# A change to a kernel

A Trainium2 kernel in raw Bass. Each change is traced through the code before it is run; then its result is given, and at the end why.

## The inputs

From the reference program:

~~~python
D_MODEL = 2048
BATCH = 1
SEQ = 1024
DEPTH = 1
DEC_BATCH = 1
DEC_SEQ = 64
PAST_LEN = 512
CHUNK = 64
HEAD_DIM = 64
N_HEADS_A = D_MODEL // (2 * HEAD_DIM)
N_KV_A = 2
G_A = N_HEADS_A // N_KV_A
WINDOW = 128
WINDOW_CHUNKS = WINDOW // CHUNK
N_HEADS_B = D_MODEL // (2 * HEAD_DIM)
N_KV_B = 2
G_B = N_HEADS_B // N_KV_B
N_IDX_HEADS = 8
IDX_DIM = 64
TOPK_MAX = 256
QUERY_BLOCK = 128
NUM_BUCKETS = 32
MAX_DISTANCE = 128
WIDTH_A = N_HEADS_A * HEAD_DIM
WIDTH_B = N_HEADS_B * HEAD_DIM
D_MIX = WIDTH_A + WIDTH_B
IN_SIZES = (WIDTH_A, N_KV_A * HEAD_DIM, N_KV_A * HEAD_DIM, WIDTH_A,
            WIDTH_B, N_KV_B * HEAD_DIM, N_KV_B * HEAD_DIM, WIDTH_B,
            N_IDX_HEADS * IDX_DIM, IDX_DIM, N_IDX_HEADS)
N_IN = sum(IN_SIZES)
ALPHA = (2.0 * DEPTH) ** 0.25
BETA = (8.0 * DEPTH) ** -0.25
LN_EPS = 1e-5
kernel_name = "hymba_swa_sink_dsa_streaming_step"
_drawn_inputs = setup_inputs
def setup_inputs(seed: int = 0) -> dict:
    key = jax.random.key(seed)
    ks = jax.random.split(key, 17)
    f32 = jnp.float32
    n = jax.random.normal
    win = min(WINDOW, PAST_LEN)
    return {
        'x_prompt': n(ks[0], (BATCH, SEQ, D_MODEL), f32),
        'x_sample': n(ks[1], (DEC_BATCH, DEC_SEQ, D_MODEL), f32),
        'cache_a_k': n(ks[2], (DEPTH, DEC_BATCH, win, N_KV_A, HEAD_DIM), f32),
        'cache_a_v': n(ks[3], (DEPTH, DEC_BATCH, win, N_KV_A, HEAD_DIM), f32),
        'cache_b_k': n(ks[4], (DEPTH, DEC_BATCH, PAST_LEN, N_KV_B, HEAD_DIM), f32),
        'cache_b_v': n(ks[5], (DEPTH, DEC_BATCH, PAST_LEN, N_KV_B, HEAD_DIM), f32),
        'cache_b_kidx': n(ks[6], (DEPTH, DEC_BATCH, PAST_LEN, IDX_DIM), f32),
        'c_prompt': n(ks[7], (BATCH, D_MODEL), f32),
        'c_sample': n(ks[8], (DEC_BATCH, D_MODEL), f32),
        'w_in': n(ks[9], (DEPTH, D_MODEL, N_IN), f32) * D_MODEL ** -0.5,
        'w_out': n(ks[10], (DEPTH, D_MIX, D_MODEL), f32) * (D_MIX ** -0.5 * BETA),
        'sink_a': 0.5 * n(ks[11], (DEPTH, N_HEADS_A), f32),
        'w_ada': n(ks[12], (DEPTH, D_MODEL, 3 * D_MODEL), f32) * (0.5 * D_MODEL ** -0.5),
        'b_ada': 0.02 * n(ks[13], (DEPTH, 3 * D_MODEL), f32),
        'ln_g': 1.0 + 0.02 * n(ks[14], (DEPTH, D_MODEL), f32),
        'ln_b': 0.02 * n(ks[15], (DEPTH, D_MODEL), f32),
        'rel_bias': 0.2 * n(ks[16], (NUM_BUCKETS, N_HEADS_A + N_HEADS_B), f32),
    }
def setup_inputs(seed=0):
    import zlib
    import numpy as np
    out = dict(_drawn_inputs(seed))
    spreads = {}
    factors = {'cache_a_k': 8.0,
     'cache_a_v': 8.0,
     'cache_b_k': 7.13,
     'cache_b_v': 5.862,
     'cache_b_kidx': 6.795,
     'sink_a': 58.73,
     'ln_g': 7.732,
     'ln_b': 7.648,
     'rel_bias': 8.0}
    for name, (base, spread) in spreads.items():
        noise = np.random.default_rng([zlib.crc32(name.encode()), seed]).standard_normal(out[name].shape)
        drawn = base * np.exp(spread * noise) if base else spread * noise
        out[name] = __import__('jax').numpy.asarray(drawn.astype(out[name].dtype))
    for name, factor in factors.items():
        out[name] = (out[name] * factor).astype(out[name].dtype)
    return out
~~~

## The kernel

This version passes the check below. Parts that the changes do not touch are left out, as marked.

~~~python
from contextlib import ExitStack
import concourse.bass as bass
from concourse import mybir
F32 = mybir.dt.float32
F32R = mybir.dt.float32r
BF16 = mybir.dt.bfloat16
ALU = mybir.AluOpType
ACT = mybir.ActivationFunctionType
AX_X = mybir.AxisListType.X
ds = bass.ds
P = 128
D = 2048
KT = D // P
PROMPT, SAMPLE = 1024, 64
TOK = PROMPT + SAMPLE
NTILE = PROMPT // P + 1
PAST = 512
WIN = 128
HD = 64
CHUNK = 64
IDX_HEADS = 8
TOPK_P, TOPK_S = 256, (PAST + SAMPLE) // 4
ALPHA = 2.0 ** 0.25
EPS = 1e-5
MASKED = -1e30
TAKEN = -3e38
QA, KA, VA, GA, QB, KB, VB, GB, QI, KI, N_IN = 0, 1024, 1152, 1280, 2304, 3328, 3456, 3584, 4608, 5120, 5192
TCH = [(0, 364), (364, 728), (728, 1088)]
WCH = 4
RAW, SPLIT = 4, 2
Y_GROUPS = [range(0, 5), range(5, NTILE)]
Y_BANKS = [[(0, 1), (2, 3), (4,)], [(5, 6), (7,), (8,)]]
YC = 256
YN = D // YC
YK = 2
YG = KT // YK
REL0, NREL = -255, 384
def tile_rows(t):
    return P if t < NTILE - 1 else SAMPLE
def idx_keys(t):
    return P * (t + 1) if t < NTILE - 1 else PAST + SAMPLE
IDX_TILES = list(range(2, NTILE))
SC_OFF, at = {}, 0
# ... lines 44 to 46 left out
SC_COLS = at
MK_OFF, at = {}, 0
# ... lines 49 to 51 left out
MK_COLS = at
IDX_PIECES = [(t, k, min(k + 512, idx_keys(t))) for t in IDX_TILES for k in range(0, idx_keys(t), 512)]
class Count:
    def __init__(self, ctx, nc, name, credit=0):
        self.sem, self.credit = ctx.enter_context(nc.semaphore(name)), credit
    def at(self, n):
        return n + self.credit
class Group:
    def __init__(self, name):
        self.a = name == "a"
        self.cache = WIN if self.a else PAST
        self.keys = PROMPT + self.cache + SAMPLE
        self.blocks = self.keys // P + 1
        self.s_slots = 3 if self.a else 2
        self.p_slots = 6 if self.a else 3
        self.t_lag, self.v_lag = (4, 5) if self.a else (3, 3)
        self.gate_lag = self.v_lag + 2 if self.a else 6
        self.pt_slots = 2
        self.units = [(pp, t, h) for pp in range(2) for t in range(NTILE) for h in range(2)]
        self.pieces = []
        for u, (_, t, _) in enumerate(self.units):
            b = self.block_list(t)
            cut = [b] if self.a else ([b[:4], b[4:]] if len(b) > 4 else [b])
            self.pieces += [(u, c) for c in cut]
    def span(self, t):
        if t == NTILE - 1:
            return PROMPT, self.keys
        return (max(0, P * (t - 1)) if self.a else 0), P * (t + 1)
    def block_list(self, t):
        lo, hi = self.span(t)
        return list(range(lo // P, (hi + P - 1) // P))
    def block_rows(self, b):
        return CHUNK if b == self.blocks - 1 else P
    def near(self, t):
        lo, hi = self.span(t)
        if t == NTILE - 1:
            return hi - lo - 192, hi - lo, 0, 192
        n = min(256, hi - lo)
        return hi - lo - n, hi - lo, 256 - n, 256
def program(nc, io, outs, upto=4):
    ctx = ExitStack()
    with ctx:
        build(nc, ctx, io, outs, upto)
def build(nc, ctx, io, outs, upto):
    def sb(name, shape, dt=F32, where=ctx):
        return where.enter_context(nc.sbuf_tensor(name, shape, dt))
    def sem(name):
        return ctx.enter_context(nc.semaphore(name))
    counts = []
    def count(name, credit=0):
        counts.append(Count(ctx, nc, name, credit))
        return counts[-1]
    lines_d = nc.dram_tensor("bias_lines", (2, 16, NREL), F32, kind="Internal").ap()
    tabs_d = nc.dram_tensor("bias_tables", (32, P, 256), F32, kind="Internal").ap()
    z_d = nc.dram_tensor("z_transposed", (4, 1024, TOK), F32, kind="Internal").ap()
    kta_d = nc.dram_tensor("keys_a_transposed", (P, PROMPT + WIN + SAMPLE), F32, kind="Internal").ap()
    ktb_d = nc.dram_tensor("keys_b_transposed", (P, PROMPT + PAST + SAMPLE), F32, kind="Internal").ap()
    va_d = nc.dram_tensor("values_a", (PROMPT, P), F32, kind="Internal").ap()
    gate_d = nc.dram_tensor("gate_rows", (2, D), F32, kind="Internal").ap()
# ... lines 111 to 141 left out
    psum = ctx.enter_context(nc.psum_tensor("psum", [P, 8, 512], F32))
# ... lines 143 to 152 left out
    def chained():
        chain[0] += 1
        return chain[0]
# ... lines 156 to 169 left out
    idx = sb("indexer", [P, 3648])
# ... lines 171 to 175 left out
    gpart = sb("gate_part", [2, 4, 256], where=s2)
# ... lines 177 to 180 left out
    masks = idx[:, 0:MK_COLS // 2].bitcast(BF16)
    cache_in = stage[:, 0:896]
    kv_out = stage[:, 896:2048].rearrange("p (t c) -> p t c", t=NTILE)
    gate_ring = [stage[:, 1024 * i:1024 * i + 1024].rearrange("p (k n) -> p k n", k=4) for i in range(2)]
    s3 = ExitStack()
    over_stage = sb("over_stage", [P, 2048], where=s3)
    gT = over_stage[:, 0:TOK]
    mix = over_stage[:, TOK:TOK + 2 * P].rearrange("p (i n) -> p i n", i=2)
    over_zev = sb("over_z_evacuated", [P, 2 * TOK], where=s3)
    kz = sb("keys_transposed", [P, 2, 1600], where=s3)
    q_early = sb("q_transposed", [P, TOK], where=s3)
    tabs_early = sb("bias_tables_sb", [P, 2, 256], where=s3)
    qT = [q_early[:, :], over_zev[:, 0:TOK]]
    tabs = [tabs_early[:, :, :], over_zev[:, TOK:TOK + 512].rearrange("p (h c) -> p h c", h=2)]
    stat = sb("softmax_stats", [P, 6, 8], where=s3)
    s3.close()
    v_sb = idx[:, 2592:2592 + 13 * HD].rearrange("p (b d) -> p b d", d=HD)
    halves = [raw[:, i, :] for i in range(4)] + [p_more[:, 512 * i:512 * i + 512] for i in range(2)]
    pslot = [halves, [raw[:, 0:2, :].rearrange("p a b -> p (a b)"), raw[:, 2:4, :].rearrange("p a b -> p (a b)"), p_more[:, :]]]
    s4 = ExitStack()
    y_first = sb("y_rows", [P, 5, D], where=s4)
    lnst = sb("ln_stats", [P, 4, 5], where=s4)
    s4.close()
    at = [0]
    def of_idx(n):
        at[0] += n
        return idx[:, at[0] - n:at[0]]
# ... lines 208 to 214 left out
    def y_rows(g, i):
        if g == 0:
            return y_first[:, i, :].rearrange("p (k n) -> p k n", n=P)
        return plain[:, 0, :, P * i:P * i + P]
# ... lines 219 to 240 left out
    kv_stored = count("kv_stored")
    gw_loaded = [count(f"gw_loaded{s}") for s in range(2)]
    gw_used = count("gw_used", 2)
    g_copied = count("g_copied", 1)
    g_sum = count("g_sum")
    g_stored = count("g_stored")
    g_free = count("g_free", 1)
# ... lines 248 to 250 left out
    HEAD = [(KI, 72)] + [(QI + P * i, P) for i in range(4)] + [(KA, P), (VA, P), (KB, P), (VB, P)]
    NH = len(HEAD)
    LOOP = [QA, GA, QB, GB]
    NM = NH + 8 * len(LOOP)
    def logit_units(pair):
        return [("logit", pair, h, t, a, b) for t, a, b in IDX_PIECES for h in range(2)]
    def token_units(m, tiles):
        return [("token", m, tiles[i:i + 4]) for i in range(0, len(tiles), 4)]
    SMALL = {0: [("cache_ki",), ("cache_bk",), ("cache_ak",)],
# ... lines 260 to 263 left out
    def small_after(m, ch):
        u = SMALL.get(m, [])
        if m == NH:
            return u
        n = (len(u) + WCH - 1) // WCH
        return u[n * ch:n * ch + n]
    def bank(i):
        return psum[:, i, :]
    def z_bank(m, c):
        return bank(3 * (m % 2) + c)
    def small_bank(n):
        return bank(6 + n % 2)
    groups = [Group("a"), Group("b")]
    S3 = []
    for g, n in zip(groups, "ab"):
        names = {}
        for k, credit in dict(kv_loaded=0, q_loaded0=0, q_loaded1=0, tab_loaded0=0, tab_loaded1=0, g_loaded=0,
                              tab_masked=0, s_ready=19, near_added=0, max_ready=19, shifted=6, exp_done=0,
                              rden_ready=0, normed=0, t_ready=6, pt_ready=2, pv_done=2,
                              gated=2, mix_lo=2).items():
            names[k] = count(f"{n}_{k}", credit)
        S3.append(names)
    y_done = count("y_done", 1)
    y_read = count("y_read", 10)
    y_added = count("y_added", 1)
    gate_loaded = count("gate_loaded")
# ... lines 290 to 294 left out
    def y_tile(g, n, i):
        return n * len(Y_GROUPS[g]) + (YN * len(Y_GROUPS[0]) * g + i + 1)
    GATE_LOADS = [16 * (g + 1 + 1 + len(tiles)) for g, tiles in enumerate(Y_GROUPS)]
    Z_STORES = 16
    KT_STORES = 6
    KV_STORES = 11
    kt_stored = count("kt_stored")
    SMALL_UNITS = sum(len(v) for v in SMALL.values())
    W2 = 3 * NM
    def pieces_before(g, u):
        if u < 0:
            return -sum(1 for v, _ in g.pieces if v >= len(g.units) + u)
        return sum(1 for v, _ in g.pieces if v < u)
    def s_psum(g, u):
        if g.a:
            return bank(u % 3)
        return psum[:, 2 * (u % 2):2 * (u % 2) + 2, :].rearrange("p b n -> p (b n)")
    def row_of(ap, offset, n):
        return bass.AP(ap.tensor, offset, [[0, P], [1, n]])
    def flat(ap):
        return ap.rearrange("p a n -> p (a n)")
    block = ctx.enter_context(nc.Block())
    @block.sync
    def _(sp):
# ... lines 319 to 328 left out
        with sp.Fori(0, 4) as j:
            for k in range(KT):
                sp.wait_ge(ada_used.sem, ada_used.at(j * KT + (k + 1 - 4)))
                sp.dma_start(ada[:, k % 4, :, :], w_ada[:, k, 0:2, ds(j * 512, 512)]).then_inc(ada_loaded[k % 4].sem, 16)
                if k == 3:
                    sp.wait_ge(xT_ready.sem, xT_ready.at(j * 4))
                    sp.dma_start(xb[:, 0:8, :], x_p[:, :, ds(j * 512, 512)]).then_inc(x_loaded.sem, 16)
                    sp.dma_start(xb[0:SAMPLE, 8, :], x_s[:, ds(j * 512, 512)]).then_inc(x_loaded.sem, 16)
        def load_w(m, ch, col, width):
            sp.wait_ge(lo_ready.sem, lo_ready.at(m * WCH + (ch + 1 - RAW)))
            sp.dma_start(raw3[ch][:, :, 0:width], w_in[:, WCH * ch:WCH * ch + WCH, ds(col, width)])\
              .then_inc(raw_loaded[ch].sem, 16)
# ... lines 341 to 344 left out
                sp.wait_ge(ada_used.sem, ada_used.at(4 * KT))
                sp.wait_ge(xT_ready.sem, xT_ready.at(16))
                sp.wait_ge(hl_ready.sem, hl_ready.at(16))
                sp.dma_start(cache_in[:, 0:256].rearrange("p (b d) -> p b d", d=HD), cache_ki.rearrange("(b p) d -> p b d", p=P)).then_inc(cache_loaded.sem, 16)
                sp.dma_start(cache_in[:, 256:768].rearrange("p (b d) -> p b d", d=P), cache_bk.rearrange("(b p) d -> p b d", p=P)).then_inc(cache_loaded.sem, 16)
                sp.dma_start(cache_in[:, 768:896], cache_ak).then_inc(cache_loaded.sem, 16)
        sp.wait_ge(kv_stored.sem, kv_stored.at(16 * KV_STORES))
        with sp.Fori(0, 8) as r:
            for b, col in enumerate(LOOP):
                for ch in range(WCH):
                    load_w(r * 4 + (NH + b), ch, r * P + col, P)
                sp.wait_ge(gw_used.sem, gw_used.at(r * 4 + (b + 1 - 2)))
                sp.dma_start(gate_ring[b % 2], w_ada[:, 4 * b:4 * b + 4, 2, ds(r * 256, 256)]).then_inc(gw_loaded[b % 2].sem, 16)
        if upto < 3:
            return
        sp.wait_ge(zs[0].sem, zs[0].at(16 * (Z_STORES - 1)))
        sp.wait_ge(kt_stored.sem, kt_stored.at(16 * KT_STORES))
        sp.wait_ge(tabs_stored.sem, tabs_stored.at(16))
        sp.wait_ge(mask_ready.sem, mask_ready.at(1))
        for gi, g in enumerate(groups):
# ... lines 365 to 369 left out
            if gi:
                sp.wait_ge(S3[0]["pv_done"].sem, S3[0]["pv_done"].at(4 * len(groups[0].pieces)))
                sp.wait_ge(S3[0]["gated"].sem, S3[0]["gated"].at(72))
            with sp.Fori(0, 2) as kv:
                sp.wait_ge(s["pv_done"].sem, s["pv_done"].at(kv * (2 * len(g.pieces))))
                for half in range(2):
                    sp.dma_start(kz[64 * half:64 * half + 64, half, 0:g.keys], kt_src[ds(kv * 64, 64), :]).then_inc(s["kv_loaded"].sem, 16)
                sp.dma_start(v_sb[:, 0:8, :], v_src.rearrange("(b p) d -> p b d", p=P)[:, :, ds(kv * 64, 64)]).then_inc(s["kv_loaded"].sem, 16)
                sp.dma_start(v_sb[:, 8:8 + nc_b, :], vc_src.rearrange("(b p) d -> p b d", p=P)[:, :, ds(kv * 64, 64)]).then_inc(s["kv_loaded"].sem, 16)
                sp.dma_start(v_sb[0:64, 8 + nc_b, :], vn_src[:, ds(kv * 64, 64)]).then_inc(s["kv_loaded"].sem, 16)
                with sp.Fori(0, 2) as jj:
                    body = kv * 2 + jj
                    for pp in range(2):
                        pair = body * 2 + pp
                        sp.wait_ge(s["s_ready"].sem, s["s_ready"].at(body * 36 + 18 * (pp - 1)))
                        sp.dma_start(qT[pp], z_d[2 * gi, ds(pair * P, P), :]).then_inc(s[f"q_loaded{pp}"].sem, 16)
                        sp.wait_ge(s["max_ready"].sem, s["max_ready"].at(body * 36 + 18 * (pp - 1)))
                        sp.dma_start(tabs[pp], tabs_d[ds(pair * 2 + 16 * gi, 2)].rearrange("h p c -> p h c")).then_inc(s[f"tab_loaded{pp}"].sem, 16)
                        sp.wait_ge(s["gated"].sem, s["gated"].at(body * 18 + 9 * pp))
                        if g.a and pp == 0:
                            sp.wait_ge(gw_used.sem, gw_used.at(32))
                            for z in zs:
                                sp.wait_ge(z.sem, z.at(16 * Z_STORES))
                        sp.dma_start(gT[:, :], z_d[2 * gi + 1, ds(pair * P, P), :]).then_inc(s["g_loaded"].sem, 16)
        if upto < 4:
            return
        sp.wait_ge(S3[1]["pv_done"].sem, S3[1]["pv_done"].at(4 * len(groups[1].pieces)))
        sp.wait_ge(S3[1]["mix_lo"].sem, S3[1]["mix_lo"].at(72))
        sp.wait_ge(g_stored.sem, g_stored.at(16 * 8))
        for g, tiles in enumerate(Y_GROUPS):
            with sp.Fori(0, YN // 2) as n2:
                for nn in range(2):
                    n = n2 * 2 + nn
                    c = n + YN * g
                    for k in range(YG):
                        sp.wait_ge(lo_ready.sem, lo_ready.at(c * YG + (k + NM * WCH + 1 - RAW)))
                        sp.dma_start(raw[:, k % RAW, :].rearrange("p (k n) -> p k n", k=YK),
                                     w_out[:, YK * k:YK * k + YK, ds(n * YC, YC)]).then_inc(raw_loaded[k % RAW].sem, 16)
                        if k == RAW:
                            sp.wait_ge(y_added.sem, y_added.at(y_tile(g, n - 1, len(tiles) - 1)))
                            for w in range(g + 1):
                                sp.dma_start(gatec[:, w, :], row_of(gate_d, n * YC + w * D, YC)).then_inc(gate_loaded.sem, 16)
                            sp.dma_start(b_gate, row_of(io["b_ada"], n * YC + 2 * D, YC)).then_inc(gate_loaded.sem, 16)
                            full = [t for t in tiles if t < NTILE - 1]
                            for i, t in enumerate(full):
                                sp.dma_start(xres[:, i, :, :], x_p[:, t, ds(n * YC, YC)].rearrange("p (k n) -> p k n", n=P)).then_inc(gate_loaded.sem, 16)
                            if g:
                                sp.dma_start(xres[0:SAMPLE, len(full), :, :], x_s[:, ds(n * YC, YC)].rearrange("p (k n) -> p k n", n=P)).then_inc(gate_loaded.sem, 16)
            if g == 0:
                sp.wait_ge(y_done.sem, y_done.at(3 * YN))
# ... lines 420 to 422 left out
    def _(act):
# ... lines 424 to 426 left out
        with act.Fori(0, 4) as j:
            act.wait_ge(mod_ready.sem, mod_ready.at(j + 1))
            for dt in range(4):
# ... lines 430 to 432 left out
                XT = psum[:, 3 * (dt % 2):3 * (dt % 2) + 3, :].rearrange("p b n -> p (b n)")
# ... lines 434 to 436 left out
                ins.then_inc(hf_ready.sem, 1)
        def hi_of(m, ch, width=P):
            act.wait_ge(raw_loaded[ch].sem, raw_loaded[ch].at(m * 16 + 16))
            if ch == 1:
                act.wait_ge(z_done.sem, z_done.at(m * 3))
            else:
                act.wait_ge(w_used.sem, w_used.at(m * 3 + (0, 0, 1, 2)[ch]))
            act.activation(whi[:, ch % SPLIT, :].rearrange("p (k n) -> p k n", k=WCH)[:, :, 0:width],
                           raw3[ch][:, :, 0:width], ACT.Copy).then_inc(hi_ready.sem, 1)
# ... lines 446 to 448 left out
        def small_unit(u):
            n = ln[0]
            ln[0] += 1
            B = small_bank(n)
# ... lines 453 to 488 left out
            elif u[0] == "token":
# ... lines 490 to 500 left out
                if ts[-1] == 8:
# ... lines 502 to 507 left out
                    if po is not None:
                        act.dma_start(po.rearrange("(t p) d -> p t d", p=P), kv_out[:, 0:8, :]).then_inc(kv_stored.sem, 16)
                    act.dma_start(so, kv_out[0:64, 8, :]).then_inc(kv_stored.sem, 16)
        def z_chunks(m, parity, dst, scale=1.0, func=ACT.Copy):
            for c, (a, b) in enumerate(TCH):
                act.wait_ge(z_done.sem, z_done.at(m * 3 + (c + 1)))
                ins = act.activation(dst[:, a:b], bank(3 * parity + c)[:, 0:b - a], func, scale=scale)
            ins.then_inc(z_read.sem, 1)
        hi_of(0, 0, 72)
        for m, (col, width) in enumerate(HEAD):
# ... lines 518 to 526 left out
            if m == 0:
                for c, (a, b) in enumerate(TCH):
                    act.wait_ge(z_done.sem, z_done.at(c + 1))
                    Z = bank(c)
# ... lines 531 to 537 left out
            else:
                if m == 1:
                    act.wait_ge(kt_stored.sem, kt_stored.at(32))
                if m in (3, 4):
                    act.wait_ge(l_done.sem, l_done.at(6 + 24 * (m - 2)))
# ... lines 543 to 546 left out
                if m == 7:
                    act.wait_ge(l_done.sem, l_done.at(6 + 24 * 4 + 1))
                    act.wait_ge(kt_stored.sem, kt_stored.at(32 + 32))
                if m == 8:
                    act.wait_ge(l_done.sem, l_done.at(6 + 24 * 4 + 1 + 3))
                z_chunks(m, parity, zev[:, parity, :])
                if m in (5, 7):
                    act.wait_ge(z_read.sem, z_read.at(m + 1))
                    dst = kta_d if m == 5 else ktb_d
                    act.dma_start(dst[:, 0:PROMPT], zev[:, parity, 0:PROMPT]).then_inc(kt_stored.sem, 16)
                    act.dma_start(dst[:, dst.shape[1] - SAMPLE:dst.shape[1]], zev[:, parity, PROMPT:TOK]).then_inc(kt_stored.sem, 16)
        for u in small_after(NH, 0):
            small_unit(u)
        act.wait_ge(kt_stored.sem, kt_stored.at(16 * KT_STORES))
        def main_tiles(r, last=False):
            for b, col in enumerate(LOOP):
                m = r * 4 + (NH + b)
                parity = (NH + b) % 2
                for ch in range(1, WCH):
                    hi_of(m, ch)
                if b < 3 or not last:
                    hi_of(m + 1, 0)
                if b == 3:
                    act.wait_ge(gw_used.sem, gw_used.at(r * 4 + 4))
                    act.wait_ge(g_free.sem, g_free.at(r))
                    for i in range(4):
                        ins = act.activation(gpart[:, i, :], bank(6)[32 * i:32 * i + 2, 0:256], ACT.Copy)
                    ins.then_inc(g_copied.sem, 1)
                act.wait_ge(zs[parity].sem, zs[parity].at((r * 2 + b // 2) * 16))
                is_q = col in (QA, QB)
                z_chunks(m, parity, zev[:, parity, :], HD ** -0.5 if is_q else 1.0, ACT.Copy if is_q else ACT.Silu)
                act.wait_ge(z_read.sem, z_read.at(m + 1))
                act.dma_start(z_d[b, ds(r * P, P), :], zev[:, parity, :]).then_inc(zs[parity].sem, 16)
        hi_of(NH, 0)
        with act.Fori(0, 7) as r:
            main_tiles(r)
        main_tiles(7, last=True)
        if upto < 3:
            act.wait_ge(kv_stored.sem, kv_stored.at(16 * KV_STORES))
            return
        for gi, g in enumerate(groups):
            s = S3[gi]
            NP = len(g.pieces)
            if gi:
                act.wait_ge(S3[0]["pv_done"].sem, S3[0]["pv_done"].at(4 * len(groups[0].pieces)))
            with act.Fori(0, 4) as body:
                def exp(u):
                    pp, t, h = g.units[u]
                    r, n = tile_rows(t), g.span(t)[1] - g.span(t)[0] + g.a
                    st = stat[0:r, u % 6, :]
                    act.wait_ge(s["shifted"].sem, s["shifted"].at(body * 36 + (u + 1)))
                    pa = pslot[gi][u % g.p_slots][0:r, 0:n]
                    act.activation(pa, pa, ACT.Exp, bias=st[:, 1:2], accum_out=st[:, 2:3]).then_inc(s["exp_done"].sem, 1)
                def copy_T(k):
# ... lines 601 to 605 left out
                    T = bank(4 + k % 2)
# ... lines 607 to 621 left out
        def hi_out(g, n, k):
            c = n + YN * g
            act.wait_ge(raw_loaded[k % RAW].sem, raw_loaded[k % RAW].at(c * (16 * YG // RAW) + (16 * (k // RAW + 1) + 16 * NM)))
            if k == 1:
                act.wait_ge(y_done.sem, y_done.at(c * 3))
            else:
                act.wait_ge(w_used.sem, w_used.at(c * (YG - 1) + (W2 + max(k - 1, 0))))
            act.activation(whi[:, k % SPLIT, :], raw[:, k % RAW, :], ACT.Copy).then_inc(hi_ready.sem, 1)
        def std(g):
            act.wait_ge(ln_var.sem, ln_var.at(g + 1))
            act.activation(lnst[:, 2, :], lnst[:, 1, :], ACT.Sqrt).then_inc(ln_std.sem, 1)
        def store_y(g):
            for i, t in enumerate(Y_GROUPS[g]):
                r = tile_rows(t)
                act.wait_ge(ln_done.sem, ln_done.at(t + 1))
                act.dma_start((y_p[P * t:P * t + P, :] if t < 8 else y_s).rearrange("p (k n) -> p k n", n=P), y_rows(g, i)[0:r])\
                   .then_inc(y_stored.sem, 16)
# ... lines 639 to 651 left out
        store_y(1)
        act.wait_ge(y_stored.sem, y_stored.at(16 * NTILE))
        act.wait_ge(kv_stored.sem, kv_stored.at(16 * KV_STORES))
    @block.gpsimd
    def _(pool):
        pool.wait_ge(lines_ready.sem, lines_ready.at(1))
        pool.dma_start(lines_d.rearrange("g h n -> h g n"), line[:, :, :]).then_inc(lines_stored.sem, 16)
        pool.wait_ge(lines_stored.sem, lines_stored.at(16))
        pool.dma_start(tabs_d, bass.AP(lines_d.tensor, 127, [[NREL, 32], [-1, P], [1, 256]])).then_inc(tabs_stored.sem, 16)
        with pool.Fori(0, 4) as j:
            for dt in range(4):
                n = j * 4 + dt
                pool.wait_ge(hh_ready.sem, hh_ready.at(n + 1))
                k = j * 4 + dt
                pool.tensor_tensor(hl[:, ds(k, 1), :].rearrange("p a n -> p (a n)"), hf[:, dt % 2, :],
                                   hh[:, ds(k, 1), :].rearrange("p a n -> p (a n)").bitcast(F32), ALU.subtract).then_inc(hl_ready.sem, 1)
        def lo_of(m, ch, width=P):
            pool.wait_ge(hi_ready.sem, hi_ready.at(m * WCH + (ch + 1)))
            v = lambda w: w[:, ch % SPLIT, :].rearrange("p (k n) -> p k n", k=WCH)[:, :, 0:width]
            pool.tensor_tensor(v(wlo), raw3[ch][:, :, 0:width], v(whi).bitcast(F32), ALU.subtract).then_inc(lo_ready.sem, 1)
        for m, (col, width) in enumerate(HEAD):
            for ch in range(WCH):
                lo_of(m, ch, width)
        with pool.Fori(0, 8) as r:
            for b in range(4):
                for ch in range(WCH):
                    lo_of(r * 4 + (NH + b), ch)
            pool.wait_ge(g_copied.sem, g_copied.at(r + 1))
            for i in range(3):
                pool.tensor_tensor(gpart[:, 0, :], gpart[:, 0, :], gpart[:, i + 1, :], ALU.add).then_inc(g_sum.sem, 1)
                pool.wait_ge(g_sum.sem, g_sum.at(r * 3 + (i + 1)))
            pool.dma_start(gate_d[:, ds(r * 256, 256)], gpart[:, 0, :]).then_inc(g_stored.sem, 16)
            pool.wait_ge(g_stored.sem, g_stored.at(r * 16 + 16))
            pool.sem_inc(g_free.sem, 1)
        if upto < 3:
            return
        for gi, g in enumerate(groups):
            s = S3[gi]
            with pool.Fori(0, 4) as body:
                def norm(u):
                    pp, t, h = g.units[u]
                    r, n = tile_rows(t), g.span(t)[1] - g.span(t)[0]
                    pool.wait_ge(s["rden_ready"].sem, s["rden_ready"].at(body * 36 + (u + 1)))
                    pool.sem_inc(waits_apart.sem, 1)
                    pa = pslot[gi][u % g.p_slots][0:r, 0:n]
                    pool.tensor_scalar(pa, pa, stat[0:r, u % 6, 5:6], 1.0, ALU.mult, ALU.mult).then_inc(s["normed"].sem, 1)
                def mix_lo(i):
                    pp, t = i // NTILE, i % NTILE
                    r = tile_rows(t)
                    pool.wait_ge(s["gated"].sem, s["gated"].at(body * 18 + (i + 1)))
                    kt_ = body * 2 + (pp + 8 * gi)
                    sl = lambda w: w[:, ds(kt_, 1), P * t:P * t + r].rearrange("p a n -> p (a n)")
                    pool.tensor_tensor(sl(hl), mix[:, i % 2, 0:r], sl(hh).bitcast(F32), ALU.subtract).then_inc(s["mix_lo"].sem, 1)
                for step in range(36 + g.gate_lag):
                    if step < 36:
# ... lines 707 to 712 left out
        with pool.Fori(0, YN * len(Y_GROUPS)) as c:
            for k in range(YG):
                pool.wait_ge(hi_ready.sem, hi_ready.at(c * YG + (k + NM * WCH + 1)))
                pool.tensor_tensor(wlo[:, k % SPLIT, :], raw[:, k % RAW, :], whi[:, k % SPLIT, :].bitcast(F32), ALU.subtract).then_inc(lo_ready.sem, 1)
    @block.vector
    def _(dve):
        dve.wait_ge(small_T.sem, small_T.at(1))
        dve.tensor_copy(cT[:, :], bank(0)[:, 0:32]).then_inc(small_c.sem, 1)
        dve.wait_ge(small_T.sem, small_T.at(2))
        dve.tensor_copy(b_col[:, :], bank(1)[:, 0:48]).then_inc(small_c.sem, 1)
        dve.wait_ge(small_T.sem, small_T.at(3))
        dve.tensor_copy(line[:, 0, :], bank(2)[0:16, 0:NREL])
        dve.tensor_copy(line[:, 1, 0:1], bank(3)[0:16, 0:1]).then_inc(dve_chain.sem, 1)
        dve.wait_ge(dve_chain.sem, chained())
        dve.tensor_scalar(line[:, 1, 1:NREL], bank(3)[0:16, 1:NREL], line[:, 1, 0:1], None, ALU.subtract)
# ... lines 728 to 733 left out
        with dve.Fori(0, 4) as j:
# ... lines 735 to 741 left out
            MT = bank(7)[:, 0:16].rearrange("p (e w) -> p e w", w=2)
# ... lines 743 to 756 left out
        for pair in range(4):
# ... lines 758 to 802 left out
        dve.memset(kz[0:64, 1, :], 0.0).then_inc(k_zeroed.sem, 1)
        dve.wait_ge(lo_ready.sem, lo_ready.at(NM * WCH))
        dve.wait_ge(mask_ready.sem, mask_ready.at(1))
        for gi, g in enumerate(groups):
            s = S3[gi]
            NP = len(g.pieces)
            if gi:
                dve.wait_ge(S3[0]["t_ready"].sem, S3[0]["t_ready"].at(4 * len(groups[0].pieces)))
                dve.wait_ge(S3[0]["mix_lo"].sem, S3[0]["mix_lo"].at(72))
            with dve.Fori(0, 4) as body:
                def shift(u):
                    pp, t, h = g.units[u]
                    r = tile_rows(t)
                    lo, hi = g.span(t)
                    nlo, nhi, tlo, thi = g.near(t)
                    n = hi - lo
                    st = stat[0:r, u % 6, :]
                    if t == 0 and h == 0:
                        dve.wait_ge(s[f"tab_loaded{pp}"].sem, s[f"tab_loaded{pp}"].at(body * 16 + 16))
                        if g.a:
                            dve.memset(tabs[pp][0:64, :, 192:256], MASKED)
                            dve.memset(tabs[pp][64:128, :, 0:64], MASKED).then_inc(s["tab_masked"].sem, 1)
                            dve.wait_ge(s["tab_masked"].sem, s["tab_masked"].at(body * 2 + (pp + 1)))
                    dve.wait_ge(s["s_ready"].sem, s["s_ready"].at(body * 36 + (u + 1)))
                    S = s_psum(g, u)[0:r, 0:n]
# ... lines 828 to 833 left out
                    if g.a:
                        dve.tensor_tensor_reduce(pa, S, tab, 1.0, -3e38, ALU.add, ALU.max, st[:, 0:1]).then_inc(s["max_ready"].sem, 1)
                        head = body * 4 + (2 * pp + h)
                        dve.tensor_copy(pslot[gi][u % g.p_slots][0:r, n:n + 1], sinkb[0:r, ds(head, 1)])
# ... lines 838 to 840 left out
                    else:
                        dve.tensor_tensor(S[:, nlo:nhi], S[:, nlo:nhi], tab, ALU.add).then_inc(s["near_added"].sem, 1)
                        dve.wait_ge(s["near_added"].sem, s["near_added"].at(body * 36 + (u + 1)))
                        dve.sem_inc(waits_apart.sem, 1)
                        mk = masks[0:r, MK_OFF[t]:MK_OFF[t] + n]
                        dve.tensor_tensor_reduce(pa, S, mk, 1.0, -3e38, ALU.add, ALU.max, st[:, 0:1]).then_inc(s["max_ready"].sem, 1)
                        dve.wait_ge(s["max_ready"].sem, s["max_ready"].at(body * 36 + (u + 1)))
                        dve.tensor_scalar(st[:, 1:2], st[:, 0:1], -1.0, None, ALU.mult).then_inc(s["shifted"].sem, 1)
                def denominator(u):
                    _, t, _ = g.units[u]
                    r = tile_rows(t)
                    st = stat[0:r, u % 6, :]
                    dve.wait_ge(s["exp_done"].sem, s["exp_done"].at(body * 36 + (u + 1)))
                    dve.reciprocal(st[:, 5:6], st[:, 2:3]).then_inc(s["rden_ready"].sem, 1)
                def gate(i):
                    pp, t = i // NTILE, i % NTILE
                    r = tile_rows(t)
                    if t == 0:
                        dve.wait_ge(s["g_loaded"].sem, s["g_loaded"].at(body * 32 + 16 * (pp + 1)))
                    dve.wait_ge(s["pv_done"].sem, s["pv_done"].at(body * NP + pieces_before(g, 2 * i + 2)))
                    dve.wait_ge(s["mix_lo"].sem, s["mix_lo"].at(body * 18 + (i + 1 - 2)))
                    kt_ = body * 2 + (pp + 8 * gi)
                    O, G = bank(6 + i % 2)[:, 0:r], gT[:, P * t:P * t + r]
                    dve.tensor_tensor(mix[:, i % 2, 0:r], O, G, ALU.mult)
                    dve.tensor_tensor(hh[:, ds(kt_, 1), P * t:P * t + r].rearrange("p a n -> p (a n)"), O, G, ALU.mult).then_inc(s["gated"].sem, 1)
                for step in range(36 + g.gate_lag):
                    if step < 36:
                        shift(step)
                    if 1 <= step <= 36:
# ... lines 870 to 873 left out
        if upto < 4:
            return
        dve.wait_ge(S3[1]["mix_lo"].sem, S3[1]["mix_lo"].at(72))
        dve.wait_ge(S3[1]["t_ready"].sem, S3[1]["t_ready"].at(4 * len(groups[1].pieces)))
        dve.memset(lnst[:, 1, :], 1.0).then_inc(dve_chain.sem, 1)
        dve.wait_ge(dve_chain.sem, chained())
        for g, tiles in enumerate(Y_GROUPS):
            base4 = chain[0]
            with dve.Fori(0, YN // 2) as n2:
                for nn in range(2):
# ... lines 884 to 889 left out
                    for i, t in enumerate(tiles):
# ... lines 891 to 893 left out
                        Y = bank(3 * nn + b)[0:r, YC * e:YC * e + YC].rearrange("p (k n) -> p k n", n=P)
# ... lines 895 to 927 left out
    def _(pe):
# ... lines 929 to 932 left out
        for gi in range(2):
# ... lines 934 to 964 left out
        def products(m, parity, ch, width=P):
# ... lines 966 to 968 left out
            for k in range(WCH):
                kt_ = WCH * ch + k
                w = lambda x: x[:, ch % SPLIT, P * k:P * k + width]
                for c, (a, b) in enumerate(TCH):
                    Z = bank(3 * parity + c)[0:width, 0:b - a]
# ... lines 974 to 981 left out
        def small_unit(u):
            n = ln[0]
            ln[0] += 1
            B = small_bank(n)
            pe.wait_ge(l_read.sem, l_read.at(n + 1 - 2))
            if u[0] == "cache_ki":
                pe.wait_ge(cache_loaded.sem, cache_loaded.at(48))
                for b in range(4):
                    ins = pe.transpose(B[0:64, P * b:P * b + P], cache_in[:, HD * b:HD * b + HD], ident[:, :])
            elif u[0] == "cache_bk":
                for b in range(4):
                    ins = pe.transpose(B[:, P * b:P * b + P], cache_in[:, 256 + P * b:384 + P * b], ident[:, :])
            elif u[0] == "cache_ak":
                ins = pe.transpose(B[:, 0:P], cache_in[:, 768:896], ident[:, :])
            elif u[0] == "wi":
                pe.wait_ge(z_read.sem, z_read.at(1))
                for t in range(NTILE):
                    r = tile_rows(t)
                    ins = pe.matmul(B[0:r, 8 * t:8 * t + 8], wi_rows[64:72, P * t:P * t + r], ident[64:72, 64:72], start=True, stop=True)
            elif u[0] == "ki":
                for i, t in enumerate(u[1]):
                    r = tile_rows(t)
                    src = kidup[0:64, P * t:P * t + r] if t < 8 else kidup[0:64, 1536:1600]
                    ins = pe.transpose(B[0:r, 64 * i:64 * i + 64], src, ident[0:64, 0:64])
            elif u[0] == "logit":
                _, pair, h, t, a, b = u
                pe.wait_ge(z_read.sem, z_read.at(pair + 2))
                r = tile_rows(t)
                ko = 0 if t < NTILE - 1 else PROMPT
                q = zev[64 * h:64 * h + 64, (pair + 1) % 2, P * t:P * t + r]
                ins = pe.matmul(B[0:r, 0:b - a], q, kidup[64 * h:64 * h + 64, ko + a:ko + b], start=True, stop=True)
            elif u[0] == "token":
                _, m, ts = u
                pe.wait_ge(z_read.sem, z_read.at(m + 1))
                for i, t in enumerate(ts):
                    r = tile_rows(t)
                    ins = pe.transpose(B[0:r, P * i:P * i + P], zev[:, m % 2, P * t:P * t + r], ident[:, :])
            ins.then_inc(l_done.sem, 1)
# ... lines 1020 to 1026 left out
        pe.wait_ge(l_read.sem, l_read.at(sum(len(v) for v in SMALL.values())))
        with pe.Fori(0, 8) as r:
            for b in range(4):
                m = r * 4 + (NH + b)
                for ch in range(WCH):
                    products(m, (NH + b) % 2, ch)
                    if ch == 1:
                        pe.wait_ge(gw_loaded[b % 2].sem, gw_loaded[b % 2].at(r * 32 + 16 * (b // 2 + 1)))
                        if b == 0:
                            pe.wait_ge(g_copied.sem, g_copied.at(r))
                        for i in range(4):
                            ins = pe.matmul(bank(6)[32 * i:32 * i + 2, 0:256], cTv[:, 4 * b + i, :], gate_ring[b % 2][:, i, :],
# ... lines 1039 to 1042 left out
        for gi, g in enumerate(groups):
            s = S3[gi]
            NP = len(g.pieces)
            if gi:
                pe.wait_ge(S3[0]["max_ready"].sem, S3[0]["max_ready"].at(4 * 36))
                pe.wait_ge(S3[0]["gated"].sem, S3[0]["gated"].at(4 * 18))
            else:
                pe.wait_ge(z_read.sem, z_read.at(NM))
                pe.wait_ge(g_copied.sem, g_copied.at(8))
                pe.wait_ge(k_zeroed.sem, k_zeroed.at(1))
            with pe.Fori(0, 4) as body:
                def q_k(u):
                    pp, t, h = g.units[u]
                    r = tile_rows(t)
                    lo, hi = g.span(t)
                    if t == 0 and h == 0:
                        pe.wait_ge(s[f"q_loaded{pp}"].sem, s[f"q_loaded{pp}"].at(body * 16 + 16))
                        if pp == 0:
                            pe.wait_ge(s["kv_loaded"].sem, s["kv_loaded"].at((body // 2) * 80 + 80))
                    pe.wait_ge(s["max_ready"].sem, s["max_ready"].at(body * 36 + (u + 1 - g.s_slots)))
                    if r < P:
                        pe.sem_inc(waits_apart.sem, 1)
                    S = s_psum(g, u)
# ... lines 1066 to 1069 left out
                def transposes(k):
# ... lines 1071 to 1077 left out
                    T = bank(4 + k % 2)
# ... lines 1079 to 1082 left out
                        ins = pe.transpose(T[0:n, r * i:r * i + r], pslot[gi][u % g.p_slots][0:r, a:a + n], ident[0:r, 0:r])
                    ins.then_inc(s["t_ready"].sem, 1)
                def p_v(k):
                    u, blocks = g.pieces[k]
                    pp, t, h = g.units[u]
                    r = tile_rows(t)
                    i_t = NTILE * pp + t
                    bl = g.block_list(t)
                    if h == 0 and blocks[0] == bl[0]:
                        pe.wait_ge(s["gated"].sem, s["gated"].at(body * 18 + (i_t + 1 - 2)))
                    pe.wait_ge(s["pt_ready"].sem, s["pt_ready"].at(body * NP + (k + 1)))
                    if r < P:
                        pe.sem_inc(waits_apart.sem, 1)
                    O = bank(6 + i_t % 2)[64 * h:64 * h + 64, 0:r]
# ... lines 1097 to 1110 left out
        if upto < 4:
            return
        pe.wait_ge(S3[1]["mix_lo"].sem, S3[1]["mix_lo"].at(72))
        pe.wait_ge(S3[1]["max_ready"].sem, S3[1]["max_ready"].at(4 * 36))
        for g, tiles in enumerate(Y_GROUPS):
            with pe.Fori(0, YN // 2) as n2:
                for nn in range(2):
                    n = n2 * 2 + nn
                    for k in range(KT):
                        q, part = k // YK, YC * (k % YK)
                        if k % YK == 0:
                            pe.wait_ge(lo_ready.sem, lo_ready.at((n + YN * g) * YG + (q + NM * WCH + 1)))
                        w_hi, w_lo = (w[:, q % SPLIT, part:part + YC] for w in (whi, wlo))
                        for b, pair in enumerate(Y_BANKS[g]):
                            if k == 0:
                                pe.wait_ge(y_read.sem, y_read.at(y_tile(g, n - 2, pair[-1] - tiles[0])))
                            Yb = bank(3 * nn + b)
                            for e, t in enumerate(pair):
                                r = tile_rows(t)
                                tok = slice(P * t, P * t + r)
                                Y = Yb[0:r, YC * e:YC * e + YC]
# ... lines 1132 to 1140 left out
_INS = ["x_prompt", "x_sample", "cache_a_k", "cache_a_v", "cache_b_k", "cache_b_v", "cache_b_kidx", "c_prompt",
        "c_sample", "w_in", "w_out", "sink_a", "w_ada", "b_ada", "ln_g", "ln_b", "rel_bias"]
_OUTS = [(1, 1024, 2048), (1, 64, 2048),
         (1, 1, 128, 2, 64), (1, 1, 128, 2, 64), (1, 1, 1024, 2, 64), (1, 1, 1024, 2, 64), (1, 1, 1024, 64),
         (1, 1, 64, 2, 64), (1, 1, 64, 2, 64), (1, 1, 64, 2, 64), (1, 1, 64, 2, 64), (1, 1, 64, 64)]
def _bucket(rel):
    n = abs(rel)
    b = n if n < 8 else min(8 + max(k for k in range(16) if n * n >= 64 * 2 ** k), 15)
    return b + (16 if rel > 0 else 0)
def kernel(**inputs):
# ... lines 1151 to 1156 left out
    def give(name, a):
        arrays[f"in_{name}_dram"] = a
        args[name] = nc.dram_tensor(f"in_{name}_dram", a.shape, _mybir.dt.from_np(a.dtype), kind="ExternalInput").ap()
# ... lines 1160 to 1166 left out
    outs = [nc.dram_tensor(f"out_{i}_dram", s, F32, kind="ExternalOutput").ap() for i, s in enumerate(_OUTS)]
# ... lines 1168 to 1171 left out
~~~

## The check

Each version is built for the chip and then run in the instruction-level simulator with its race detector on. The run must end, and the outputs must be finite and agree with the reference within bounds. A version can fail by a data race, a semaphore race, a deadlock, NaN or inf, wrong values, a read of memory that it has not written, or a refusal by the build. The simulator fills memory that was never written with NaN and refuses most reads of bytes that still belong to an earlier tile.

## Change 1, to the kernel above

~~~diff
--- before.py
+++ after.py
@@ -63,11 +63,12 @@
         self.keys = PROMPT + self.cache + SAMPLE
         self.blocks = self.keys // P + 1
         self.s_slots = 3 if self.a else 2
+        self.order = list(range(NTILE)) if self.a else [7, 0, 6, 1, 5, 2, 4, 3, 8]
         self.p_slots = 6 if self.a else 3
         self.t_lag, self.v_lag = (4, 5) if self.a else (3, 3)
         self.gate_lag = self.v_lag + 2 if self.a else 6
         self.pt_slots = 2
-        self.units = [(pp, t, h) for pp in range(2) for t in range(NTILE) for h in range(2)]
+        self.units = [(pp, t, h) for pp in range(2) for t in self.order for h in range(2)]
         self.pieces = []
         for u, (_, t, _) in enumerate(self.units):
             b = self.block_list(t)
@@ -184,7 +185,7 @@
     gate_ring = [stage[:, 1024 * i:1024 * i + 1024].rearrange("p (k n) -> p k n", k=4) for i in range(2)]
     s3 = ExitStack()
     over_stage = sb("over_stage", [P, 2048], where=s3)
-    gT = over_stage[:, 0:TOK]
+    g_first = over_stage[:, 0:TOK]
     mix = over_stage[:, TOK:TOK + 2 * P].rearrange("p (i n) -> p i n", i=2)
     over_zev = sb("over_z_evacuated", [P, 2 * TOK], where=s3)
     kz = sb("keys_transposed", [P, 2, 1600], where=s3)
@@ -192,8 +193,10 @@
     tabs_early = sb("bias_tables_sb", [P, 2, 256], where=s3)
     qT = [q_early[:, :], over_zev[:, 0:TOK]]
     tabs = [tabs_early[:, :, :], over_zev[:, TOK:TOK + 512].rearrange("p (h c) -> p h c", h=2)]
-    stat = sb("softmax_stats", [P, 6, 8], where=s3)
+    g_last = sb("g_transposed", [P, TOK], where=s3)
+    gT = [g_first, g_last[:, :]]
     s3.close()
+    stat = idx[:, 3424:3472].rearrange("p (s c) -> p s c", s=6)
     v_sb = idx[:, 2592:2592 + 13 * HD].rearrange("p (b d) -> p b d", d=HD)
     halves = [raw[:, i, :] for i in range(4)] + [p_more[:, 512 * i:512 * i + 512] for i in range(2)]
     pslot = [halves, [raw[:, 0:2, :].rearrange("p a b -> p (a b)"), raw[:, 2:4, :].rearrange("p a b -> p (a b)"), p_more[:, :]]]
@@ -277,10 +280,10 @@
     S3 = []
     for g, n in zip(groups, "ab"):
         names = {}
-        for k, credit in dict(kv_loaded=0, q_loaded0=0, q_loaded1=0, tab_loaded0=0, tab_loaded1=0, g_loaded=0,
+        for k, credit in dict(kv_loaded=0, q_loaded0=0, q_loaded1=0, tab_loaded0=0, tab_loaded1=0, g_loaded0=0, g_loaded1=0,
                               tab_masked=0, s_ready=19, near_added=0, max_ready=19, shifted=6, exp_done=0,
                               rden_ready=0, normed=0, t_ready=6, pt_ready=2, pv_done=2,
-                              gated=2, mix_lo=2).items():
+                              gated=11, mix_lo=2).items():
             names[k] = count(f"{n}_{k}", credit)
         S3.append(names)
     y_done = count("y_done", 1)
@@ -348,11 +351,12 @@
                 sp.dma_start(cache_in[:, 0:256].rearrange("p (b d) -> p b d", d=HD), cache_ki.rearrange("(b p) d -> p b d", p=P)).then_inc(cache_loaded.sem, 16)
                 sp.dma_start(cache_in[:, 256:768].rearrange("p (b d) -> p b d", d=P), cache_bk.rearrange("(b p) d -> p b d", p=P)).then_inc(cache_loaded.sem, 16)
                 sp.dma_start(cache_in[:, 768:896], cache_ak).then_inc(cache_loaded.sem, 16)
-        sp.wait_ge(kv_stored.sem, kv_stored.at(16 * KV_STORES))
         with sp.Fori(0, 8) as r:
             for b, col in enumerate(LOOP):
                 for ch in range(WCH):
                     load_w(r * 4 + (NH + b), ch, r * P + col, P)
+                if b == 0:
+                    sp.wait_ge(kv_stored.sem, kv_stored.at(16 * KV_STORES))
                 sp.wait_ge(gw_used.sem, gw_used.at(r * 4 + (b + 1 - 2)))
                 sp.dma_start(gate_ring[b % 2], w_ada[:, 4 * b:4 * b + 4, 2, ds(r * 256, 256)]).then_inc(gw_loaded[b % 2].sem, 16)
         if upto < 3:
@@ -385,12 +389,13 @@
                         sp.dma_start(qT[pp], z_d[2 * gi, ds(pair * P, P), :]).then_inc(s[f"q_loaded{pp}"].sem, 16)
                         sp.wait_ge(s["max_ready"].sem, s["max_ready"].at(body * 36 + 18 * (pp - 1)))
                         sp.dma_start(tabs[pp], tabs_d[ds(pair * 2 + 16 * gi, 2)].rearrange("h p c -> p h c")).then_inc(s[f"tab_loaded{pp}"].sem, 16)
-                        sp.wait_ge(s["gated"].sem, s["gated"].at(body * 18 + 9 * pp))
+                        sp.wait_ge(s["gated"].sem, s["gated"].at(body * 18 + 9 * (pp - 1)))
                         if g.a and pp == 0:
                             sp.wait_ge(gw_used.sem, gw_used.at(32))
+                            sp.wait_ge(g_free.sem, g_free.at(8))
                             for z in zs:
                                 sp.wait_ge(z.sem, z.at(16 * Z_STORES))
-                        sp.dma_start(gT[:, :], z_d[2 * gi + 1, ds(pair * P, P), :]).then_inc(s["g_loaded"].sem, 16)
+                        sp.dma_start(gT[pp], z_d[2 * gi + 1, ds(pair * P, P), :]).then_inc(s[f"g_loaded{pp}"].sem, 16)
         if upto < 4:
             return
         sp.wait_ge(S3[1]["pv_done"].sem, S3[1]["pv_done"].at(4 * len(groups[1].pieces)))
@@ -557,21 +562,23 @@
                     act.dma_start(dst[:, dst.shape[1] - SAMPLE:dst.shape[1]], zev[:, parity, PROMPT:TOK]).then_inc(kt_stored.sem, 16)
         for u in small_after(NH, 0):
             small_unit(u)
-        act.wait_ge(kt_stored.sem, kt_stored.at(16 * KT_STORES))
         def main_tiles(r, last=False):
             for b, col in enumerate(LOOP):
                 m = r * 4 + (NH + b)
                 parity = (NH + b) % 2
-                for ch in range(1, WCH):
-                    hi_of(m, ch)
-                if b < 3 or not last:
-                    hi_of(m + 1, 0)
+                hi_of(m, 1)
+                hi_of(m, 2)
                 if b == 3:
                     act.wait_ge(gw_used.sem, gw_used.at(r * 4 + 4))
                     act.wait_ge(g_free.sem, g_free.at(r))
                     for i in range(4):
                         ins = act.activation(gpart[:, i, :], bank(6)[32 * i:32 * i + 2, 0:256], ACT.Copy)
                     ins.then_inc(g_copied.sem, 1)
+                hi_of(m, 3)
+                if b < 3 or not last:
+                    hi_of(m + 1, 0)
+                if b == 0:
+                    act.wait_ge(kt_stored.sem, kt_stored.at(16 * KT_STORES))
                 act.wait_ge(zs[parity].sem, zs[parity].at((r * 2 + b // 2) * 16))
                 is_q = col in (QA, QB)
                 z_chunks(m, parity, zev[:, parity, :], HD ** -0.5 if is_q else 1.0, ACT.Copy if is_q else ACT.Silu)
@@ -675,12 +682,13 @@
         with pool.Fori(0, 8) as r:
             for b in range(4):
                 for ch in range(WCH):
+                    if (b, ch) == (3, 3):
+                        pool.wait_ge(g_copied.sem, g_copied.at(r + 1))
+                        for i in range(3):
+                            pool.tensor_tensor(gpart[:, 0, :], gpart[:, 0, :], gpart[:, i + 1, :], ALU.add).then_inc(g_sum.sem, 1)
+                            pool.wait_ge(g_sum.sem, g_sum.at(r * 3 + (i + 1)))
+                        pool.dma_start(gate_d[:, ds(r * 256, 256)], gpart[:, 0, :]).then_inc(g_stored.sem, 16)
                     lo_of(r * 4 + (NH + b), ch)
-            pool.wait_ge(g_copied.sem, g_copied.at(r + 1))
-            for i in range(3):
-                pool.tensor_tensor(gpart[:, 0, :], gpart[:, 0, :], gpart[:, i + 1, :], ALU.add).then_inc(g_sum.sem, 1)
-                pool.wait_ge(g_sum.sem, g_sum.at(r * 3 + (i + 1)))
-            pool.dma_start(gate_d[:, ds(r * 256, 256)], gpart[:, 0, :]).then_inc(g_stored.sem, 16)
             pool.wait_ge(g_stored.sem, g_stored.at(r * 16 + 16))
             pool.sem_inc(g_free.sem, 1)
         if upto < 3:
@@ -696,7 +704,7 @@
                     pa = pslot[gi][u % g.p_slots][0:r, 0:n]
                     pool.tensor_scalar(pa, pa, stat[0:r, u % 6, 5:6], 1.0, ALU.mult, ALU.mult).then_inc(s["normed"].sem, 1)
                 def mix_lo(i):
-                    pp, t = i // NTILE, i % NTILE
+                    pp, t = i // NTILE, g.order[i % NTILE]
                     r = tile_rows(t)
                     pool.wait_ge(s["gated"].sem, s["gated"].at(body * 18 + (i + 1)))
                     kt_ = body * 2 + (pp + 8 * gi)
@@ -817,7 +825,7 @@
                     nlo, nhi, tlo, thi = g.near(t)
                     n = hi - lo
                     st = stat[0:r, u % 6, :]
-                    if t == 0 and h == 0:
+                    if (t, h) == (g.order[0], 0):
                         dve.wait_ge(s[f"tab_loaded{pp}"].sem, s[f"tab_loaded{pp}"].at(body * 16 + 16))
                         if g.a:
                             dve.memset(tabs[pp][0:64, :, 192:256], MASKED)
@@ -853,14 +861,14 @@
                     dve.wait_ge(s["exp_done"].sem, s["exp_done"].at(body * 36 + (u + 1)))
                     dve.reciprocal(st[:, 5:6], st[:, 2:3]).then_inc(s["rden_ready"].sem, 1)
                 def gate(i):
-                    pp, t = i // NTILE, i % NTILE
+                    pp, t = i // NTILE, g.order[i % NTILE]
                     r = tile_rows(t)
-                    if t == 0:
-                        dve.wait_ge(s["g_loaded"].sem, s["g_loaded"].at(body * 32 + 16 * (pp + 1)))
+                    if t == g.order[0]:
+                        dve.wait_ge(s[f"g_loaded{pp}"].sem, s[f"g_loaded{pp}"].at(body * 16 + 16))
                     dve.wait_ge(s["pv_done"].sem, s["pv_done"].at(body * NP + pieces_before(g, 2 * i + 2)))
                     dve.wait_ge(s["mix_lo"].sem, s["mix_lo"].at(body * 18 + (i + 1 - 2)))
                     kt_ = body * 2 + (pp + 8 * gi)
-                    O, G = bank(6 + i % 2)[:, 0:r], gT[:, P * t:P * t + r]
+                    O, G = bank(6 + i % 2)[:, 0:r], gT[pp][:, P * t:P * t + r]
                     dve.tensor_tensor(mix[:, i % 2, 0:r], O, G, ALU.mult)
                     dve.tensor_tensor(hh[:, ds(kt_, 1), P * t:P * t + r].rearrange("p a n -> p (a n)"), O, G, ALU.mult).then_inc(s["gated"].sem, 1)
                 for step in range(36 + g.gate_lag):
@@ -1055,7 +1063,7 @@
                     pp, t, h = g.units[u]
                     r = tile_rows(t)
                     lo, hi = g.span(t)
-                    if t == 0 and h == 0:
+                    if (t, h) == (g.order[0], 0):
                         pe.wait_ge(s[f"q_loaded{pp}"].sem, s[f"q_loaded{pp}"].at(body * 16 + 16))
                         if pp == 0:
                             pe.wait_ge(s["kv_loaded"].sem, s["kv_loaded"].at((body // 2) * 80 + 80))
~~~

### Trace

1. Hunks in order:
   - `Group.order`: identity for a, `[7,0,6,1,5,2,4,3,8]` for b. `units` is built from it.
   - `gT` becomes two buffers: `g_first` (over_stage) and `g_last`, a new [P,1088]. `stat` moves to `idx[:, 3424:3472]`.
   - `g_loaded` splits into `g_loaded0/1`. The `gated` credit goes from 2 to 11.
   - SP: the `kv_stored` wait moves after the b=0 weight loads. The gate load waits 9 gates less, waits `g_free`, and targets `gT[pp]`.
   - ACT: the `kt_stored` wait and the gpart copy are moved between `hi_of` calls.
   - Pool: the gpart sum moves before `lo_of` of (3,3). `mix_lo` takes t from `g.order`.
   - DVE: `shift` and `gate` test `g.order[0]`. `gate` takes t from `g.order` and reads `gT[pp]`.
   - PE: `q_k` tests `g.order[0]`.

2. Space. s3 was 2048+2176+3200+1088+512+48 = 9072 words. It is now 9024+1088 = 10112 words, 40448 bytes. s4 needs 5·2048 + 20 = 10260 words, 41040 bytes. The two stacks appear to share one region, so s3 stays below s4's peak and the growth is covered.

3. `stat` in `idx`. `v_sb` covers 2592 to 2592+832 = 3424, and `stat` covers 3424 to 3472 of 3648, so they do not meet. Masks end at MK_COLS//2, whose defining lines are left out; `v_sb` already starts above them. DVE waits `mask_ready` before its first stat write. The phase 4 loads on SP come after group b's final `pv_done` and `mix_lo` 72, after every stat reader. The names placed by lines 208-214 are left out, so nothing more is claimed.

4. Who owned the bytes of `g_last`? It sits at word offset 9024 of the region, where s2 tensors such as `gpart` may lie. The last gpart reader is the Pool DMA, followed by `g_stored`, then `g_free`. SP now waits `g_free.at(8)` = 9, which is credit 1 plus eight increments, at pp=0 of group a, before either gate load. The `gpart` overlap is closed by that line.

5. Gate reload, group a. For body 0, pp 0 the wait is at(-9) = 2; pp 1 is at(0) = 11, credit only. For body 1, pp 0 it is at(9): the nine gates of body 0's pp 0 have read `g_first`. For body 1, pp 1 it is at(18): the nine gates of pp 1 are done. Body 3, pp 1 gives at(54), also right. `g_loaded{pp}` gains 16 per body and DVE waits body·16+16: 16, 32, 48, 64. Each DMA follows the gates that waited for the previous one, so two DMAs never share the semaphore in flight. The Trainium skill's DMA page warns against exactly that sharing, and the split avoids it.

6. `kv_stored` on SP. `kv_out` lies in `stage`, as does `gate_ring`; `raw3` is loaded before the wait and the wait still stands before the first `gate_ring` DMA. The stores come from ACT's small units, issued before `hi_of(NH, 0)`, so they need none of the delayed loads. No cycle.

7. `kt_stored` on ACT. The stores at m=5 and m=7 read `zev` parity 1. The first loop tile is m=9, b=0, parity 1, and its `z_chunks` comes after the moved wait. The `hi_of` calls passed over touch only `raw3` and `whi`. Closed by `if b == 0: act.wait_ge(kt_stored...)`.

8. Could the moved gpart copy deadlock? At r=0, b=3, m=12, ACT does `hi_of(12,1)` and `hi_of(12,2)`, then waits `gw_used.at(4)`. PE makes the fourth gate product after chunk 1, needing lo chunk 1, which Pool does before its stop at (3,3), and `gw_loaded[1]`, whose DMA waits `gw_used.at(2)`. All are reachable. Pool waits `g_copied.at(1)` and ACT supplies it before `hi_of(12,3)`. For r=7, `g_free.at(7)` follows Pool's r=6 round. Each gpart sum waits `g_sum`, including the last before the DMA. Closed.

9. Group a with identity order. Position equals tile, so `units`, `gate`, `mix_lo` and `q_k` behave as before. For `p_v` at t=0 the wait is at(-1) = 10 against 11 given, and at t=1 at(0) = 11. Raising the credit does not alter real counts where `.at` is used.

10. Group b: do all users of a tile position follow the new order? `gate(i)` takes `t = g.order[i % NTILE]` but reads `bank(6 + i % 2)`, with i the position. `mix_lo` takes t from `g.order` too, and reads `mix[:, i % 2]`, with i the position. `p_v`, untouched, has `i_t = NTILE * pp + t`, the tile number, and uses it in `pe.wait_ge(s["gated"].sem, s["gated"].at(body * 18 + (i_t + 1 - 2)))` and in `O = bank(6 + i_t % 2)`.

11. First trip of b, body 0. Unit 0 is (0,7,0), with blocks 0..7 cut into `[0..3]` and `[4..7]`. `p_v(0)`: h=0 and `blocks[0] == bl[0]`, so the gated wait is taken with i_t = 7: at(6) = 17. The semaphore holds the 11 credits, so six real gates are required. The first comes from `gate(0)`, which waits `pv_done.at(pieces_before(g, 2))`. Units 0 and 1 are tile 7 with two pieces each, so that is at(4). `pv_done` needs PE to finish `p_v(0)` to `p_v(3)`, and PE is stopped in `p_v(0)`.

12. Can anything else raise b's `gated`? Its only printed real increment is in `gate`. The credit is a fixed 11, already added to the threshold by `.at`. The larger credit does not help, because both sides shift. Gate 0 and `p_v(0)` wait on each other on every schedule. The left-out tail of `p_v` comes after this wait and cannot lift it.

13. A second consequence would lie behind it: tile 7 would accumulate into bank 7 while `gate(0)` reads bank 6. Tile 0 at position 1 would use bank 6 while `gate(1)` reads bank 7. The machine never gets that far.

14. Weighing: the phase 2 moves and group a close on printed waits. The certain fault is the first `p_v` of group b, which waits for six gates while gate 0 waits for that very product. The bank mismatch ranks behind it. The forecast is a hang as group b begins, with PE and DVE holding each other and the rest stalling behind them.

Verdict before the run: it deadlocks (chance of passing: 3 in 100).

### Result

The version deadlocked.

~~~text
DeadlockException: Deadlock detected!
simulate(): machine quiescent with 5 timeline(s) still parked — deadlock:
  Core 0: PE waits for DVE, DVE waits for PE.
  The program has branches, so an instruction said to be still to come may never run.
  Core 0: PE is stuck at I-10057 (RegisterAlu, just before kernel.py:1107): b_gated (Sem187) is 11 and must be >= 17. DVE I-5385 (TensorTensor, kernel.py:873) would add 1, but comes 30 instructions after I-5333, where DVE is stuck; 17 more instructions would add to it.
  Core 0: DVE is stuck at I-5333 (RegisterAlu, just before kernel.py:850): b_s_ready (Sem177) is 23 and must be >= 24. PE I-10017 (Matmult, kernel.py:1076) adds 1 on each pass of its loop, and PE is stuck in that loop at I-10057; 35 more instructions would add to it.
  Core 0: ACT is stuck at I-2306 (RegisterAlu, just before kernel.py:616): b_t_ready (Sem184) is 8 and must be >= 9. PE I-10038 (Matmult, kernel.py:1091) adds 1 on each pass of its loop, and PE is stuck in that loop at I-10057; 55 more instructions would add to it.
  Core 0: PL is stuck at I-3590 (EventSemaphore, just before kernel.py:705): b_rden_ready (Sem182) is 3 and must be >= 4. DVE I-5296 (Reciprocal, kernel.py:862) adds 1 on each pass of its loop, and DVE is stuck in that loop at I-5333; 35 more instructions would add to it.
  Core 0: SP is stuck at I-12027 (FusedRegOps, just before kernel.py:389): b_s_ready (Sem177) is 23 and must be >= 37. PE I-10017 (Matmult, kernel.py:1076) adds 1 on each pass of its loop, and PE is stuck in that loop at I-10057; 35 more instructions would add to it.
~~~

## Trying a fix

Steps 10 and 11 found it. b_gated at 11 is the credit alone; the 17 that PE needs is `at(6)` from `i_t` 7. DVE is stuck later in the same cycle, on b_s_ready 23. `p_v` must count positions, so `u // 2` mends both the wait and the `O` bank.

~~~diff
--- before.py
+++ after.py
@@ -1095,5 +1095,5 @@
                     pp, t, h = g.units[u]
                     r = tile_rows(t)
-                    i_t = NTILE * pp + t
+                    i_t = u // 2
                     bl = g.block_list(t)
                     if h == 0 and blocks[0] == bl[0]:
~~~

`units` holds two heads per position, so `u // 2` equals DVE's `i`, and group a is unchanged. `p_v` at positions 0 and 1 then passes on credit, and each later position waits for the gate that last read its bank. The step dispatch and the tail of `p_v` are left out; they likely go by units and pieces. The remaining risk is a fault that the hang hid, such as an unprinted owner of the bytes of `stat` or `g_last`. A pass is likely. Chance of passing: 84 in 100.

The patched version passed the check.

The run confirms that the deadlock is gone and that no second fault shows in the simulator; the patched version was not run on a chip. The patch cures the fault and gives up none of the change. "`p_v` at positions 0 and 1 then passes on credit" holds in body 0 alone: in later bodies the threshold needs real gates too, `body * 18 - 1` at position 0 and `body * 18` at position 1. "DVE is stuck later in the same cycle" is also misleading: DVE stands in `shift(4)`, which comes before `gate(0)` in its own program. The forecast guessed at the left-out step dispatch and tail of `p_v`. No hunk was tested alone.

## Why change 1 failed

The rule comes from the code: the `gated` count rises in the order in which `gate(i)` runs, so the index in any wait on it must be a position. Before the change both groups visited their tiles in identity order, so tile number and position were equal and the line in `p_v` was right.

A chip would hang too: the wait cannot be satisfied, which the Trainium skill's page on debugging hangs lists as a cause.

The trace in hindsight. The forecast was right that group b deadlocks as it begins; step 11 decided it.

The dependency between `p_v(0)` and gate 0 in steps 11, 12 and 14 holds, and it makes the hang certain. DVE had not reached gate 0 when it stopped: it was in `shift(4)`, waiting for the `q_k(4)` that PE, held in `p_v(0)`, could not issue. The trace does not name this nearer stop.

Step 13's bank mismatch follows from the code and was never reached; the patched version removes it with the same index. The patched version also met no failure from the moves in steps 2 to 9, though steps 3 and 4 rested partly on left-out lines.

To carry over. When a loop order is permuted, check every index that feeds a semaphore threshold or a bank parity on each engine, the unedited ones included, and ask whether it means the position in the order or the tile number.
